# A change to a kernel

A Trainium2 kernel in Tile. Each change is traced through the code before it is run; then its result is given, and at the end why.

## The inputs

From the reference program:

~~~python
D_MODEL = 1024
BATCH = 1
SEQ = 1024
DEPTH = 1
HEAD_DIM = 64
D_SSM = D_MODEL
SSM_HEADS = D_SSM // HEAD_DIM
SSM_GROUPS = 4
SSM_STATE = 128
CONV_WIDTH = 4
CHUNK = 128
D_ATT = D_MODEL
ATT_HEADS = D_ATT // HEAD_DIM
Q_BLOCK = 128
D_MIX = D_SSM + D_ATT
D_CONV = D_SSM + 2 * SSM_GROUPS * SSM_STATE
D_IN_PROJ = D_SSM + D_CONV + SSM_HEADS + 3 * D_ATT
D_FF = 4 * D_MODEL
EPS = 1e-5
DT_MIN = 1e-3
DT_MAX = 1e-1
kernel_name = "hybrid_ssd_stickbreaking_trunk"
_first_inputs = setup_inputs
_narrow_inputs = setup_inputs
~~~

The reference program's inputs, by name, type and shape:

~~~text
x: float32 [1, 1024, 1024]
norm_mix_g: float32 [1, 1024]
w_in: float32 [1, 1024, 6160]
conv_w: float32 [1, 4, 2048]
conv_b: float32 [1, 2048]
dt_bias: float32 [1, 16]
a_log: float32 [1, 16]
d_skip: float32 [1, 16]
ssd_norm_g: float32 [1, 1024]
att_norm_g: float32 [1, 1024]
w_out: float32 [1, 2048, 1024]
norm_mlp_g: float32 [1, 1024]
w_up: float32 [1, 1024, 4096]
w_down: float32 [1, 4096, 1024]
final_norm_g: float32 [1024]
~~~

## The kernel

This version passes the check below. Parts that the changes do not touch are left out, as marked.

~~~python
from contextlib import ExitStack
import concourse.bass as bass
import concourse.tile as tile
from concourse import mybir
from concourse._compat import with_exitstack
from concourse.masks import make_identity
F32 = mybir.dt.float32
F32R = mybir.dt.float32r
AF = mybir.ActivationFunctionType
ALU = mybir.AluOpType
PSUM = bass.MemoryType.PSUM
DRAM = bass.MemoryType.DRAM
P = 128
T = 1024
D = 1024
KT = 8
NH = 16
EPS = 1e-5
NEG = -1.0e30
BIG = 30.0
NW = 4
NZ = 4
# ... lines 23 to 33 stand in the diff
    for _ in main:
        owed += ratio
        while owed >= 1.0:
            owed -= 1.0
            if next(filler, "end") == "end":
                owed = 0.0
                break
# ... lines 41 to 47 stand in the diff
    phase = ExitStack()
    banks = {}
    def psum_phase(**counts):
        phase.close()
        banks.clear()
        banks.update(counts)
        banks["pool"] = phase.enter_context(tc.tile_pool(name="ps", bufs=1, space=PSUM, reuse_waits="tile"))
    dram = ctx.enter_context(tc.tile_pool(name="dram", bufs=1, space=DRAM))
    base = ctx.enter_context(tc.tile_pool(name="base", bufs=1))
    ws = ctx.enter_context(tc.tile_pool(name="ws", bufs=2))
    def bank(tag):
        if tag == "mm":
            return psm.tile([P, 512], F32, name="ps_mm", tag="mm")
# ... lines 61 to 88 stand in the diff
            pool.tensor_tensor(out=lo, in0=raw, in1=hi.bitcast(F32), op=ALU.subtract)
        else:
            act.copy(out=hi, in_=raw)
            e = vec if where == "vec" else pool
            e.tensor_tensor(out=lo, in0=raw, in1=hi.bitcast(F32), op=ALU.subtract)
    def unit(src, where):
        parts = []
        for j in range(2):
            raw = ws.tile([P, 512], F32, name="raw", tag="raw", bufs=2)
            nc.sync.dma_start(out=raw, in_=src[:, j * 512:j * 512 + 512])
            hi = ws.tile([P, 512], F32R, name="whi", tag="whi", bufs=NW)
            lo = ws.tile([P, 512], F32R, name="wlo", tag="wlo", bufs=NW)
            split(raw, hi, lo, where)
            parts.append((hi, lo))
        return parts
# ... lines 104 to 123 stand in the diff
            act.copy(out=dh, in_=pv)
            vec.tensor_tensor(out=dl, in0=pv, in1=dh.bitcast(F32), op=ALU.subtract)
    def gemm_steps(w, hhi, hlo, half):
        ps = bank("mm")
        n = slice(half * 512, half * 512 + 512)
        for k in range(KT):
            whi, wlo = w[k // 4]
            wc = slice(k % 4 * P, (k % 4 + 1) * P)
            mm(out=ps, lhsT=whi[:, wc], rhs=hhi[:, k, n], start=(k == 0), stop=False)
            mm(out=ps, lhsT=whi[:, wc], rhs=hlo[:, k, n], start=False, stop=False)
            mm(out=ps, lhsT=wlo[:, wc], rhs=hhi[:, k, n], start=False, stop=(k == KT - 1))
            if k < KT - 1:
                yield
        return ps
    def gemm_half(w, hhi, hlo, half):
        steps = gemm_steps(w, hhi, hlo, half)
        while True:
            try:
# ... lines 142 to 167 stand in the diff
    cdn = pa.tile([P, 8, 16], F32, name="cdn")
# ... lines 169 to 176 stand in the diff
        wd = pd.tile([P, KT, 64], F32R, name="wd")
# ... lines 178 to 203 stand in the diff
        vec.reciprocal(out=t2, in_=t2)
# ... lines 205 to 243 stand in the diff
        yield
    def conv_tile(u, ch, ac):
        w = unit(wct[u], "pool")
        xp = wide("xp")
        pool.memset(xp[:, 0:3], 0.0)
        for half in range(2):
            ps = gemm_half(w, hhi, hlo, half)
            act.copy(out=xp[:, 3 + half * 512:3 + half * 512 + 512], in_=ps)
            yield
        vec.tensor_scalar(out=ac, in0=xp[:, 0:T], scalar1=convw[:, ch, 0:1], scalar2=convb[:, ch:ch + 1],
                          op0=ALU.mult, op1=ALU.add)
        for j in range(1, 4):
            vec.scalar_tensor_tensor(out=ac, in0=xp[:, j:j + T], scalar=convw[:, ch, j:j + 1], in1=ac,
                                     op0=ALU.mult, op1=ALU.add)
        yield
    made = []
    def conv_group(g):
        xb = pa.tile([P, 4, T], F32, name="xb", tag="xb", bufs=2)
        for i, ch in enumerate((2 * g, 2 * g + 1, 8 + g, 12 + g)):
            yield from conv_tile(4 * g + i, ch, xb[:, i, :])
        act.activation(out=xb, in_=xb, func=AF.Silu)
        made.append([xb[:, i, :] for i in range(4)])
        yield
    def bc4(tl, c, g):
        return tl[:, c, 4 * g:4 * g + 4].unsqueeze(2).broadcast_to([P, 4, 64])
    def ssd_group(g, xs0, xs1, bt, ct):
        xs = (xs0, xs1)
        yts = [pa.tile([P, T], F32, name="yt", tag="yt", bufs=3) for _ in range(2)]
        state = None
        for half in range(2):
# ... lines 274 to 295 left out
            for i in range(4):
# ... lines 297 to 305 left out
                pv = ps[:, 0:256].rearrange("p (h d) -> p h d", h=4)
# ... lines 307 to 333 left out
                if i % 2 == 0:
                    tp = bank("tr")
# ... lines 336 to 344 left out
                yield
        for j in range(2):
            nc.sync.dma_start(out=ysp[2 * g + j], in_=yts[j])
    def zgroup():
        zb = pa.tile([P, 4, T], F32, name="xb", tag="xb", bufs=2)
        for j in range(NZ):
            w = unit(wct[40 + j], "pool")
            for half in range(2):
                ps = gemm_half(w, hhi, hlo, half)
                act.copy(out=zb[:, j, half * 512:half * 512 + 512], in_=ps)
                yield
        act.activation(out=zb[:, 0:NZ], in_=zb[:, 0:NZ], func=AF.Silu)
        for j in range(NZ):
            yl = wide("yl")[:, 0:T]
            nc.sync.dma_start(out=yl, in_=ysp[j])
            vec.tensor_tensor(out=zb[:, j, :], in0=zb[:, j, :], in1=yl, op=ALU.mult)
            nc.sync.dma_start(out=ygt[j], in_=zb[:, j, :])
            pool.tensor_tensor(out=yl, in0=zb[:, j, :], in1=zb[:, j, :], op=ALU.mult)
# ... lines 363 to 372 stand in the diff
        for _ in dt_stage():
            for _ in range(3):
                next(cg)
    for _ in cg:
        pass
    for g in range(4):
        drive(ssd_group(g, *made[-1]), conv_group(g + 1) if g < 3 else zgroup(), 0.8)
    def make_pb():
        return tc.tile_pool(name="pb", bufs=1, side="right", reuse_waits="tile")
    pa_.close()
    pb_ = ExitStack()
    pb = pb_.enter_context(make_pb())
    sacc = pb.tile([P, T], F32, name="sacc_a")
    pool.memset(sacc, 0.0)
# ... lines 387 to 393 stand in the diff
        with tc.high_priority(offset=HP):
            for r in range(2):
                dh = st[r]["v"][:, half * 4:half * 4 + 4, 0:64]
                dl = st[r]["v"][:, half * 4:half * 4 + 4, 64:128]
                src = tv[:, :, r * 64:r * 64 + 64]
                act.copy(out=dh, in_=src)
                vec.tensor_tensor(out=dl, in0=src, in1=dh.bitcast(F32), op=ALU.subtract)
    def run_later(all_of_them=False):
        for e in list(later):
            e[0] -= 1
            if e[0] <= 0 or all_of_them:
                later.remove(e)
                e[1]()
    def qkv(hp):
        st = [{}, {}]
        for s in st:
            for nm in ("q", "kh", "kl"):
                s[nm] = pb.tile([P, T], F32R, name=nm, tag=nm, bufs=4)
# ... lines 412 to 418 stand in the diff
                with tc.high_priority(offset=HP):
                    if which == 0:
                        for r in range(2):
                            a, b = (slice(0, 64), slice(64, 128)) if r == 0 else (slice(64, 128), slice(0, 64))
                            qs = st[r]["q"]
                            act.activation(out=qs[a, n], in_=ps[a], func=AF.Copy, scale=0.125)
                            vec.scalar_tensor_tensor(out=qs[b, n], in0=ps[a], scalar=0.125, in1=qs[a, n].bitcast(F32),
                                                     op0=ALU.mult, op1=ALU.subtract)
                    elif which == 1:
                        for r in range(2):
                            a, b = (slice(0, 64), slice(64, 128)) if r == 0 else (slice(64, 128), slice(0, 64))
                            kh, kl = st[r]["kh"], st[r]["kl"]
                            act.copy(out=kh[a, n], in_=ps[a])
                            vec.tensor_tensor(out=kl[a, n], in0=ps[a], in1=kh[a, n].bitcast(F32), op=ALU.subtract)
                            for t in (kh, kl):
                                pool.tensor_scalar(out=t[b, n], in0=t[a, n].bitcast(F32), scalar1=1.0, scalar2=0.0,
                                                   op0=ALU.mult, op1=ALU.add)
# ... lines 436 to 441 left out
    class Group:
# ... lines 443 to 449 left out
        def product_qk(self, ps, c, r, i, k0, w):
            s = heads[self.hp][r]
            lq = s["q"][:, i * P:(i + 1) * P]
            mm(out=ps[:, c:c + w], lhsT=lq, rhs=s["kh"][:, k0:k0 + w], start=True, stop=False)
            mm(out=ps[:, c:c + w], lhsT=lq, rhs=s["kl"][:, k0:k0 + w], start=False, stop=True)
        def weigh(self, a, m, segments):
            end = sum(segments)
            cut = end
            for k in segments[::-1]:
                lo = cut - k
                while cut > lo:
# ... lines 461 to 463 left out
                    vec.tensor_tensor_scan(mv, mv, mv, init, ALU.mult, ALU.min)
                    cut -= w
            cut = end - 1
            while cut > 0:
                w = cut - (cut - 1) // PIECE * PIECE
                c = slice(cut - w, cut)
                vec.tensor_tensor(out=a[:, c], in0=a[:, c], in1=m[:, cut - w + 1:cut + 1], op=ALU.mult)
                cut -= w
# ... lines 472 to 517 stand in the diff
            last = b == self.g
            tp = bank("tr")
            th = pb.tile([P, 512], F32R, name="ath", tag="ath", bufs=NA)
            tl = pb.tile([P, 512], F32R, name="atl", tag="atl", bufs=NA)
            if last:
                pool.memset(th[:, 0:P].bitcast(F32), 0.0)
                pool.memset(tl[:, 0:P].bitcast(F32), 0.0)
            for jj in (1, 0):
                for e in range(2):
                    if last and jj == 1 and e == 0:
                        continue
                    o = (1 - jj) * 256 + e * P
                    a, c = self.at[r, e]
                    c += (2 * b + jj) * P
                    nc.tensor.transpose(out=tp[:, o:o + P], in_=a[:, c:c + P], identity=ident)
            o = P if last else 0
            with tc.high_priority(offset=HP):
                act.copy(out=th[:, o:], in_=tp[:, o:])
                vec.tensor_tensor(out=tl[:, o:], in0=tp[:, o:], in1=th[:, o:].bitcast(F32), op=ALU.subtract)
            self.parts[r, b] = (th, tl)
        def product(self, r, b):
            last = b == self.g
# ... lines 540 to 550 left out
        def store(self, r, yp):
            hp, g = self.hp, self.g
            rows = slice(r * 64, r * 64 + 64)
            if r == 0:
                yts[hp, g] = (pb.tile([P, 256], F32, name="yt", tag="yt", bufs=2),
                              pb.tile([P, 256], F32, name="y2", tag="y2", bufs=2))
            yt, y2 = yts[hp, g]
            with tc.high_priority(offset=HP):
                act.copy(out=y2[rows], in_=yp[64:128])
                vec.tensor_tensor(out=yt[rows], in0=yp[0:64], in1=y2[rows], op=ALU.add)
            if r == 1:
                n = slice(g * 256, g * 256 + 256)
                nc.sync.dma_start(out=ygt[8 + hp, :, n], in_=yt)
                pool.tensor_tensor(out=y2, in0=yt, in1=yt, op=ALU.mult)
                pool.tensor_tensor(out=sacc[:, n], in0=sacc[:, n], in1=y2, op=ALU.add)
    def zgate(j):
        w = unit(wct[40 + j], "pool")
        for half in range(2):
            n = slice(half * 512, half * 512 + 512)
            yl = pb.tile([P, 512], F32, name="yl", tag="half", bufs=NH2)
            nc.sync.dma_start(out=yl, in_=ysp[j, :, n])
            ps = yield from gemm_steps(w, hhi, hlo, half)
            zs = pb.tile([P, 512], F32, name="zs", tag="half", bufs=NH2)
            act.activation(out=zs, in_=ps, func=AF.Sigmoid)
            vec.tensor_tensor(out=zs, in0=ps, in1=zs, op=ALU.mult)
            pool.tensor_tensor(out=yl, in0=yl, in1=zs, op=ALU.mult)
            nc.sync.dma_start(out=ygt[j, :, n], in_=yl)
            pool.tensor_tensor(out=zs, in0=yl, in1=yl, op=ALU.mult)
            pool.tensor_tensor(out=zacc[:, n], in0=zacc[:, n], in1=zs, op=ALU.add)
            yield
    def chain(*gens):
        for g in gens:
            yield from g
    groups = []
    for hp in range(8):
        groups += [Group(hp, 1, (0, 1)), Group(hp, 0, (0, 1))]
        groups += [Group(hp, g, (r,)) for g in (2, 3) for r in range(2)]
# ... lines 588 to 594 stand in the diff
            load()
        slots = [(n, r, b) for n, gr in enumerate(groups) for r, b in gr.turns]
        nslot = len(slots) // 8
        for k in range(len(slots) + LATE):
            if k < len(slots):
                n, r, b = slots[k]
                hp, at = divmod(k, nslot)
                if at == 0:
                    if fill is not None:
                        for _ in fill:
                            run_later()
                    fill = qkv(hp + 1) if hp < 7 else chain(*[zgate(j) for j in range(NZ, 8)])
                    nfill = 48 if hp < 7 else (8 - NZ) * 16
                    done, used = 0, 0.0
                    length = (25.6 + nfill * 0.65) / nslot
                first = (r, b) == groups[n].turns[0]
# ... lines 611 to 613 left out
            else:
                parts, at = [], nslot - 1
            if k >= LATE:
                n0, r0, b0 = slots[k - LATE]
                parts.append((0.44, lambda: groups[n0].product(r0, b0)))
            used += sum(c for c, _ in parts)
            quota = min(nfill, max(done, ((at + 1) * length - used) / 0.65 / EARLY))
            had = done
            for i, (_, step) in enumerate(parts):
                step()
                while done + 0.5 < had + (quota - had) * (i + 1) / len(parts):
                    next(fill, None)
                    run_later()
                    done += 1
        for _ in fill:
            run_later()
        run_later(True)
    def token_scale(acc, r):
        ps = bank("tr")
        for tt in range(8):
            mm(out=ps[:, 2 * tt:2 * tt + 2], lhsT=acc[:, tt * P:(tt + 1) * P], rhs=ones[:, 0:2], start=True, stop=True)
# ... lines 635 to 646 stand in the diff
                n = slice(nh * 512, nh * 512 + 512)
                t = slice(tt * P, (tt + 1) * P)
                nk = len(ahl)
                for k in range(nk):
                    (ah, al), (wh, wl) = ahl[k], whl[k]
# ... lines 652 to 658 stand in the diff
                   [pb.tile([P, 8, P], F32R, name="v2", tag="v2", bufs=4).rearrange("p a b -> p (a b)")]
        pl = px if b % 2 else pc
        return [pl.tile([P, T], F32R, name=nm, tag=nm, bufs=2) for nm in ("uh", "ul", "dh", "dl")]
    def rows_unit(src, hi, lo, where):
        for j in range(2):
            c = slice(j * 512, j * 512 + 512)
# ... lines 665 to 671 stand in the diff
            rows_unit(wout[k], dh, dl, "poollo")
            whl.append((dh, dl))
# ... lines 674 to 710 stand in the diff
            st[f] = [w] + tiles4(f // 2 + 2)
        w, uh, ul = st[f][:3]
        for half in halves:
            n = slice(half * 512, half * 512 + 512)
            ps = gemm_half(w, h2hi, h2lo, half)
            rl = pc.tile([P, 512], F32, name="rl", tag="rl", bufs=2)
            sq = pc.tile([P, 512], F32, name="usq", tag="usq", bufs=2)
            act.activation(out=rl, in_=ps, func=AF.Relu)
            pool.tensor_tensor(out=sq, in0=rl, in1=rl, op=ALU.mult)
            act.activation(out=uh[:, n], in_=rl, func=AF.Square)
            vec.tensor_tensor(out=ul[:, n], in0=sq, in1=uh[:, n].bitcast(F32), op=ALU.subtract)
    NB = 16
    st = {}
    def ups(b):
        for half in range(2):
            for f in (2 * b, 2 * b + 1):
# ... lines 727 to 746 stand in the diff
        sq = pc.tile([P, D], F32, name="sq", tag="sq", bufs=2)
        ss = pc.tile([P, 1], F32, name="ss", tag="ss", bufs=4)
        r = pc.tile([P, 1], F32, name="r", tag="r", bufs=4)
        act.activation(out=sq, in_=x1[:, tt, :], func=AF.Square, accum_out=ss)
        rms_scale(ss, r)
        vec.scalar_tensor_tensor(out=sq, in0=x1[:, tt, :], scalar=r[:, 0:1], in1=gf, op0=ALU.mult, op1=ALU.mult)
        nc.sync.dma_start(out=out[tt * P:(tt + 1) * P, :], in_=sq)
    phase.close()
def pack(inputs):
    import numpy as np
    a = {k: np.asarray(v) for k, v in inputs.items()}
    def c(v):
        return np.ascontiguousarray(v)
    w = a["w_in"][0]
    def ct(lo):
        return w[:, lo:lo + 128].reshape(8, 128, 128).transpose(1, 0, 2).reshape(128, 1024)
    units = []
    for g in range(4):
        units += [1024 + 256 * g, 1024 + 256 * g + 128, 2048 + 128 * g, 2560 + 128 * g]
    for hp in range(8):
        units += [3088 + 128 * hp, 4112 + 128 * hp, 5136 + 128 * hp]
    units += [128 * j for j in range(8)]
    rows = np.repeat(a["d_skip"][0], 64).reshape(8, 128).T
    cols = np.concatenate([
        a["conv_w"][0].reshape(4, 16, 128).transpose(2, 1, 0).reshape(128, 64),
        a["conv_b"][0].reshape(16, 128).T,
# ... lines 773 to 785 stand in the diff
        "wout": c(a["w_out"][0].reshape(16, 128, 1024)),
        "wup": c(a["w_up"][0].reshape(8, 128, 32, 128).transpose(2, 1, 0, 3).reshape(32, 128, 1024)),
        "wdown": c(a["w_down"][0].reshape(32, 128, 1024)),
    }
def kernel(**inputs):
    import concourse.bacc as bacc
    from concourse.bass_utils import run_bass_kernel_spmd
    nc = bacc.Bacc("TRN2", target_bir_lowering=False, num_devices=1)
    arrays, args = {}, []
    for name, v in pack(inputs).items():
        arrays[f"in_{name}_dram"] = v
        args.append(nc.dram_tensor(f"in_{name}_dram", v.shape, mybir.dt.from_np(v.dtype), kind="ExternalInput").ap())
    args.append(nc.dram_tensor("out_0_dram", (1024, 1024), F32, kind="ExternalOutput").ap())
    with tile.TileContext(nc) as tc:
        trunk(tc, *args)
    r = run_bass_kernel_spmd(nc, [arrays], core_ids=[0])
    return r.results[0]["out_0_dram"].reshape(1, 1024, 1024)
~~~

## The check

Each version is built for the chip and then run in the instruction-level simulator with its race detector on. The run must end, and the outputs must be finite and agree with the reference within bounds. A version can fail by a data race, a semaphore race, a deadlock, NaN or inf, wrong values, a read of memory that it has not written, or a refusal by the build. The simulator fills memory that was never written with NaN and refuses most reads of bytes that still belong to an earlier tile. Tile gives a tile its slot at its first write; tiles of one tag take their slots in the order in which the code first writes them, while other ready work may be reordered; a deadlock over slots is found when the kernel is built.

## Change 1, to the kernel above

~~~diff
--- before.py
+++ after.py
@@ -23,11 +23,14 @@
 LATER = 3
 LATE = 2
 HP = 100
+NT = 2
+VT = 'a'
 MANUAL = False
 PIECE = 1024
 UNI = 1
 NA = 3
 NH2 = 3
+NB7 = 3
 EARLY = 1.0
 def drive(main, filler, ratio):
     owed = 0.0
@@ -41,7 +44,7 @@
     for _ in filler:
         pass
 @with_exitstack
-def trunk(ctx: ExitStack, tc, x, wct, wdt, cols, hcol, g_mix, g_mlp, g_fin, wout, wup, wdown, out):
+def trunk(ctx: ExitStack, tc, x, wct, wdt, cols, g_mix, g_mlp, g_fin, wout, wup, wdown, out):
     nc = tc.nc
     mm, act, vec, pool = nc.tensor.matmul, nc.scalar, nc.vector, nc.gpsimd
     psm = ctx.enter_context(tc.tile_pool(name="psm", bufs=2, space=PSUM))
@@ -61,28 +64,25 @@
         n, w = banks[tag]
         return banks["pool"].tile([P, 512 * w], F32, name=f"ps_{tag}", tag=tag, bufs=n)
     psum_phase(tr=(2, 1), a=(3, 1), b=(1, 1))
+    hp_ = ctx.enter_context(ExitStack())
+    hpool = hp_.enter_context(tc.tile_pool(name="hT", bufs=1))
+    hhi = hpool.tile([P, KT, T], F32R, name="hhi")
+    hlo = hpool.tile([P, KT, T], F32R, name="hlo")
+    zacc = hpool.tile([P, T], F32, name="zacc")
+    pa_ = ExitStack()
+    pa = pa_.enter_context(tc.tile_pool(name="pa", bufs=1, side="right", reuse_waits="tile"))
+    def wide(name):
+        return pa.tile([P, 1028], F32, name=name, tag="wide", bufs=3)
+    xq = [pa.tile([P, 4, D], F32, name="xq", tag="xb", bufs=2) for _ in range(2)]
+    g0 = wide("g0")[:, 0:D]
+    for tt in range(8):
+        nc.sync.dma_start(out=xq[tt // 4][:, tt % 4, :], in_=x[tt * P:(tt + 1) * P, :])
+        if tt == 0:
+            nc.sync.dma_start(out=g0, in_=g_mix)
+    mhalf = base.tile([P, 16], F32, name="mhalf")
+    pool.memset(mhalf, -0.5)
     ident = base.tile([P, P], F32, name="ident")
     make_identity(nc, ident)
-    colt = base.tile([P, 104], F32, name="colt")
-    nc.sync.dma_start(out=colt, in_=cols)
-    convw = colt[:, 0:64].rearrange("p (a b) -> p a b", b=4)
-    convb = colt[:, 64:80]
-    dcol, gs, ga = colt[:, 80:88], colt[:, 88:96], colt[:, 96:104]
-    hc = base.tile([16, 2], F32, name="hc")
-    nc.sync.dma_start(out=hc, in_=hcol)
-    negm = base.tile([P, P], F32, name="negm")
-    pool.memset(negm, 0.0)
-    pool.affine_select(out=negm, in_=negm, compare_op=ALU.is_gt, fill=NEG, base=0,
-                       pattern=[[-1, P]], channel_multiplier=1)
-    causal = base.tile([P, P], F32, name="causal")
-    pool.memset(causal, 1.0)
-    pool.affine_select(out=causal, in_=causal, compare_op=ALU.is_ge, fill=0.0, base=0,
-                       pattern=[[1, P]], channel_multiplier=-1)
-    ones = base.tile([P, P], F32, name="ones")
-    pool.memset(ones, 1.0)
-    rr = base.tile([P, 16], F32, name="rr")
-    ysp = dram.tile([8, P, T], F32, name="ysp")
-    ygt = dram.tile([16, P, T], F32, name="ygt")
     def split(raw, hi, lo, where):
         if where == "pool":
             pool.tensor_scalar(out=hi, in0=raw, scalar1=1.0, scalar2=0.0, op0=ALU.mult, op1=ALU.add)
@@ -104,20 +104,18 @@
     def rms_scale(ss, r):
         pool.tensor_scalar(out=r, in0=ss, scalar1=1.0 / 1024.0, scalar2=EPS, op0=ALU.mult, op1=ALU.add)
         pool.tensor_tensor(out=r, in0=r, in1=mhalf[:, : r.shape[-1]], op=ALU.pow)
-    mhalf = base.tile([P, 16], F32, name="mhalf")
-    pool.memset(mhalf, -0.5)
-    def norm_to(xt, g, hhi, hlo, tt, pl):
-        sq = pl.tile([P, D], F32, name="sq", tag="sq", bufs=2)
+    def norm_to(xt, g, hhi, hlo, tt, pl, sq, inplace=False):
         ss = pl.tile([P, 1], F32, name="ss", tag="ss", bufs=4)
         r = pl.tile([P, 1], F32, name="r", tag="r", bufs=4)
         act.activation(out=sq, in_=xt, func=AF.Square, accum_out=ss)
         rms_scale(ss, r)
-        vec.scalar_tensor_tensor(out=sq, in0=xt, scalar=r[:, 0:1], in1=g, op0=ALU.mult, op1=ALU.mult)
+        xn = xt if inplace else sq
+        vec.scalar_tensor_tensor(out=xn, in0=xt, scalar=r[:, 0:1], in1=g, op0=ALU.mult, op1=ALU.mult)
         for b in range(2):
-            ps = bank("tr")
+            ps = bank(("tr", "a")[b])
             for k in range(4):
                 kt = b * 4 + k
-                nc.tensor.transpose(out=ps[:, k * P:(k + 1) * P], in_=sq[:, kt * P:(kt + 1) * P], identity=ident)
+                nc.tensor.transpose(out=ps[:, k * P:(k + 1) * P], in_=xn[:, kt * P:(kt + 1) * P], identity=ident)
             pv = ps.rearrange("p (k t) -> p k t", k=4)
             dh = hhi[:, b * 4:b * 4 + 4, tt * P:(tt + 1) * P]
             dl = hlo[:, b * 4:b * 4 + 4, tt * P:(tt + 1) * P]
@@ -142,26 +140,29 @@
                 next(steps)
             except StopIteration as done:
                 return done.value
-    hp_ = ctx.enter_context(ExitStack())
-    hpool = hp_.enter_context(tc.tile_pool(name="hT", bufs=1))
-    hhi = hpool.tile([P, KT, T], F32R, name="hhi")
-    hlo = hpool.tile([P, KT, T], F32R, name="hlo")
-    zacc = hpool.tile([P, T], F32, name="zacc")
-    pool.memset(zacc, 0.0)
-    s0_ = ExitStack()
-    s0 = s0_.enter_context(tc.tile_pool(name="st0", bufs=1, reuse_waits="tile"))
-    def load_x(tt):
-        xt = s0.tile([P, D], F32, name="xt", tag="xt", bufs=3)
-        nc.sync.dma_start(out=xt, in_=x[tt * P:(tt + 1) * P, :])
-        return xt
-    x0 = load_x(0)
-    g0 = s0.tile([P, D], F32, name="g0")
-    nc.sync.dma_start(out=g0, in_=g_mix)
     def norms0(*tts):
         for tt in tts:
-            norm_to(x0 if tt == 0 else load_x(tt), g0, hhi, hlo, tt, s0)
-    pa_ = ExitStack()
-    pa = pa_.enter_context(tc.tile_pool(name="pa", bufs=1, side="right", reuse_waits="tile"))
+            norm_to(xq[tt // 4][:, tt % 4, :], g0, hhi, hlo, tt, pa, wide("sq")[:, 0:D], inplace=True)
+    norms0(0, 1, 2, 3)
+    colt = base.tile([P, 136], F32, name="colt")
+    nc.sync.dma_start(out=colt, in_=cols)
+    convw = colt[:, 0:64].rearrange("p (a b) -> p a b", b=4)
+    convb = colt[:, 64:80]
+    dcol, gs, ga = colt[:, 80:88], colt[:, 88:96], colt[:, 96:104]
+    negm = base.tile([P, P], F32, name="negm")
+    pool.memset(negm, 0.0)
+    pool.affine_select(out=negm, in_=negm, compare_op=ALU.is_gt, fill=NEG, base=0,
+                       pattern=[[-1, P]], channel_multiplier=1)
+    causal = base.tile([P, P], F32, name="causal")
+    pool.memset(causal, 1.0)
+    pool.affine_select(out=causal, in_=causal, compare_op=ALU.is_ge, fill=0.0, base=0,
+                       pattern=[[1, P]], channel_multiplier=-1)
+    ones = base.tile([P, P], F32, name="ones")
+    pool.memset(ones, 1.0)
+    rr = base.tile([P, 16], F32, name="rr")
+    ysp = dram.tile([8, P, T], F32, name="ysp")
+    ygt = dram.tile([16, P, T], F32, name="ygt")
+    pool.memset(zacc, 0.0)
     dtn = pa.tile([P, 8, 16], F32, name="dtn")
     acn = pa.tile([P, 8, 16], F32, name="acn")
     ecn = pa.tile([P, 8, 16], F32, name="ecn")
@@ -169,8 +170,11 @@
     dde = pa.tile([P, 8, 16], F32, name="dde")
     ast = pa.tile([64, T], F32R, name="ast")
     id2 = pa.tile([64, 16], F32R, name="id2")
-    def wide(name):
-        return pa.tile([P, 1028], F32, name=name, tag="wide", bufs=3)
+    def exp_of(dst, src, tmp):
+        act.activation(out=tmp, in_=src, func=AF.Sigmoid, scale=-1.0)
+        act.activation(out=dst, in_=src, func=AF.Sigmoid)
+        vec.reciprocal(out=tmp, in_=tmp)
+        vec.tensor_tensor(out=dst, in0=dst, in1=tmp, op=ALU.mult)
     def dt_stage():
         wr = pd.tile([P, KT, 16], F32, name="wdt_raw")
         nc.sync.dma_start(out=wr, in_=wdt)
@@ -178,26 +182,29 @@
         vec.memset(wd.bitcast(F32), 0.0)
         act.copy(out=wd[:, :, 0:16], in_=wr)
         vec.tensor_tensor(out=wd[:, :, 32:48], in0=wr, in1=wd[:, :, 0:16].bitcast(F32), op=ALU.subtract)
-        v0, t1, t2, t3 = [pd.tile([16, T], F32, name=f"dt{i}") for i in range(4)]
-        st = pd.tile([64, T], F32, name="dst")
-        pool.memset(st, 0.0)
+        vs = pd.tile([64, T], F32, name="vs")
         for half in range(2):
             n = slice(half * 512, half * 512 + 512)
             ps = bank("mm")
             for k in range(KT):
                 mm(out=ps[0:64], lhsT=wd[:, k, :], rhs=hhi[:, k, n], start=(k == 0), stop=False)
                 mm(out=ps[0:64], lhsT=wd[:, k, :], rhs=hlo[:, k, n], start=False, stop=(k == KT - 1))
-            act.copy(out=t1[:, n], in_=ps[32:48])
-            vec.scalar_tensor_tensor(out=v0[:, n], in0=ps[0:16], scalar=hc[:, 0:1], in1=t1[:, n],
-                                     op0=ALU.add, op1=ALU.add)
+            act.copy(out=vs[:, n], in_=ps[0:64])
         yield
-        pool.tensor_scalar(out=t1, in0=v0, scalar1=BIG, scalar2=None, op0=ALU.min)
-        act.activation(out=t1, in_=t1, func=AF.Exp)
+        v0, t1, t2, t3, z = [pd.tile([P, 8, 16], F32, name=f"dt{i}") for i in range(5)]
+        ps = bank("tr")
+        for c in range(8):
+            nc.tensor.transpose(out=ps[:, c * 64:(c + 1) * 64], in_=vs[:, c * P:(c + 1) * P],
+                                identity=ident[0:64, 0:64])
+        pv = ps.rearrange("p (c k) -> p c k", c=8)
+        vec.tensor_tensor(out=v0, in0=pv[:, :, 0:16], in1=colt[:, 104:120].unsqueeze(1).broadcast_to([P, 8, 16]),
+                          op=ALU.add)
+        vec.tensor_tensor(out=v0, in0=pv[:, :, 32:48], in1=v0, op=ALU.add)
+        vec.tensor_scalar(out=t1, in0=v0, scalar1=BIG, scalar2=None, op0=ALU.min)
+        exp_of(t1, t1, t2)
         vec.tensor_scalar(out=t2, in0=t1, scalar1=1.0, scalar2=None, op0=ALU.add)
         act.activation(out=t3, in_=t2, func=AF.Ln)
         vec.tensor_scalar(out=t2, in0=t2, scalar1=1.0, scalar2=None, op0=ALU.subtract)
-        dz = st[32:48]
-        z = st[0:16]
         vec.tensor_scalar(out=z, in0=t2, scalar1=0.0, scalar2=None, op0=ALU.is_equal)
         vec.tensor_tensor(out=t2, in0=t2, in1=z, op=ALU.add)
         vec.tensor_tensor(out=t3, in0=t3, in1=z, op=ALU.add)
@@ -205,39 +212,31 @@
         vec.tensor_tensor(out=t1, in0=t1, in1=t2, op=ALU.mult)
         vec.tensor_tensor(out=t1, in0=t1, in1=t3, op=ALU.mult)
         vec.tensor_scalar(out=t2, in0=v0, scalar1=BIG, scalar2=0.0, op0=ALU.subtract, op1=ALU.max)
-        vec.tensor_tensor(out=z, in0=t1, in1=t2, op=ALU.add)
-        an = pd.tile([16, 1], F32, name="an")
-        act.activation(out=an, in_=hc[:, 1:2], func=AF.Exp)
-        vec.tensor_scalar(out=t1, in0=z, scalar1=an[:, 0:1], scalar2=-1.0, op0=ALU.mult, op1=ALU.mult)
-        vec.memset(t2, 0.0)
-        for c in range(8):
-            n = slice(c * P, (c + 1) * P)
-            vec.tensor_tensor_scan(t3[:, n], t2[:, n], t1[:, n], 0.0, ALU.add, ALU.add)
-        vec.tensor_copy(out=dz, in_=t3)
+        vec.tensor_tensor(out=dtn, in0=t1, in1=t2, op=ALU.add)
+        an = pd.tile([P, 16], F32, name="an")
+        exp_of(an, colt[:, 120:136], pd.tile([P, 16], F32, name="an2"))
+        vec.scalar_tensor_tensor(out=t1, in0=dtn, scalar=-1.0, in1=an.unsqueeze(1).broadcast_to([P, 8, 16]),
+                                 op0=ALU.mult, op1=ALU.mult)
+        tf = t1.rearrange("p c k -> p (c k)")
+        ps = bank("tr")
+        mm(out=ps[:, 0:P], lhsT=causal, rhs=tf, start=True, stop=True)
+        mm(out=ps[:, P:2 * P], lhsT=ones, rhs=tf, start=True, stop=True)
+        pv = ps[:, 0:2 * P].rearrange("p (x c k) -> p x c k", x=2, c=8)
+        act.copy(out=acn, in_=pv[:, 0])
+        act.activation(out=cdn, in_=pv[:, 1], func=AF.Exp)
+        vec.tensor_tensor(out=dde, in0=pv[:, 1], in1=acn, op=ALU.subtract)
         yield
         vec.memset(ast.bitcast(F32), 0.0)
         vec.memset(id2.bitcast(F32), 0.0)
-        act.copy(out=ast[0:16], in_=t3)
-        vec.tensor_tensor(out=ast[32:48], in0=t3, in1=ast[0:16].bitcast(F32), op=ALU.subtract)
         act.copy(out=id2[0:16], in_=ident[0:16, 0:16])
         act.copy(out=id2[32:48], in_=ident[32:48, 32:48])
-        ps = bank("tr")
-        for c in range(8):
-            nc.tensor.transpose(out=ps[:, c * 64:(c + 1) * 64], in_=st[:, c * P:(c + 1) * P],
-                                identity=ident[0:64, 0:64])
-        pv = ps.rearrange("p (c k) -> p c k", c=8)
-        act.copy(out=dtn, in_=pv[:, :, 0:16])
-        act.copy(out=acn, in_=pv[:, :, 32:48])
-        al = pd.tile([32, 8, 16], F32, name="al")
-        vec.memset(al, 0.0)
-        last = t3.rearrange("h (c l) -> h c l", c=8)[:, :, P - 1:P]
-        vec.tensor_tensor(out=al[0:16], in0=last.broadcast_to([16, 8, 16]),
-                          in1=ident[0:16, 0:16].unsqueeze(1).broadcast_to([16, 8, 16]), op=ALU.mult)
-        ps = bank("tr")
-        mm(out=ps[:, 0:P], lhsT=ones[0:32, :], rhs=al.rearrange("h c k -> h (c k)"), start=True, stop=True)
-        alb = ps[:, 0:P].rearrange("p (c k) -> p c k", c=8)
-        act.activation(out=cdn, in_=alb, func=AF.Exp)
-        vec.tensor_tensor(out=dde, in0=alb, in1=acn, op=ALU.subtract)
+        for half in range(2):
+            n = slice(half * 512, half * 512 + 512)
+            ps = bank("tr")
+            for c in range(4):
+                nc.tensor.transpose(out=ps[0:16, c * P:(c + 1) * P], in_=acn[:, half * 4 + c, :], identity=ident)
+            act.copy(out=ast[0:16, n], in_=ps[0:16])
+            vec.tensor_tensor(out=ast[32:48, n], in0=ps[0:16], in1=ast[0:16, n].bitcast(F32), op=ALU.subtract)
         act.activation(out=dde, in_=dde, func=AF.Exp)
         vec.tensor_tensor(out=dde, in0=dde, in1=dtn, op=ALU.mult)
         act.activation(out=ecn, in_=acn, func=AF.Exp)
@@ -363,10 +362,8 @@
             pool.tensor_tensor(out=zacc, in0=zacc, in1=yl, op=ALU.add)
             yield
     cg = conv_group(0)
-    norms0(0, 1, 2, 3)
     next(cg)
     norms0(4, 5, 6, 7)
-    s0_.close()
     next(cg)
     next(cg)
     with tc.tile_pool(name="pd", bufs=1, reuse_waits="tile") as pd:
@@ -387,7 +384,7 @@
     heads = {}
     later = []
     def v_parts(vt, half, st):
-        tp = bank("a")[:, 0:512]
+        tp = bank(VT)
         for j in range(4):
             nc.tensor.transpose(out=tp[:, j * P:(j + 1) * P], in_=vt[:, j * P:(j + 1) * P], identity=ident)
         tv = tp.rearrange("p (j d) -> p j d", j=4)
@@ -412,7 +409,7 @@
             s["v"] = pb.tile([P, 8, P], F32R, name="v2", tag="v2", bufs=4)
         heads[hp] = st
         for which in range(3):
-            w = unit(wct[16 + 3 * hp + which], "pool")
+            w = unit(wct[16 + 3 * hp + which], "pool" if hp else "vec")
             for half in range(2):
                 n = slice(half * 512, half * 512 + 512)
                 ps = yield from gemm_steps(w, hhi, hlo, half)
@@ -472,46 +469,44 @@
         def tiles(self):
             return (pb.tile([P, T], F32, name="a", tag="a", bufs=4),
                     pb.tile([P, T], F32, name="m", tag="m", bufs=2))
+        def sigmoids(self, a, m, o, src, w):
+            act.activation(out=m[:, o:o + w], in_=src, func=AF.Sigmoid, scale=-1.0)
+            act.activation(out=a[:, o:o + w], in_=src, func=AF.Sigmoid)
+        def mask(self, d):
+            with tc.high_priority(offset=HP):
+                vec.tensor_tensor(out=d, in0=d, in1=negm, op=ALU.add)
         def short(self):
             a, m = self.tiles()
-            ps = bank("a")
             for r in range(2):
-                self.product_qk(ps, r * 512, r, 0, 0, 256)
-                self.product_qk(ps, r * 512 + 256, r, 1, 0, 256)
-            for r in range(2):
-                for o in (r * 512, r * 512 + 384):
-                    vec.tensor_tensor(out=ps[:, o:o + P], in0=ps[:, o:o + P], in1=negm, op=ALU.add)
-            pv = ps.rearrange("p (r c) -> p r c", r=2)
-            for t, sc in ((m, -1.0), (a, 1.0)):
-                tv = t[:, 0:768].rearrange("p (r c) -> p r c", r=2)
-                act.activation(out=tv[:, :, 0:P], in_=pv[:, :, 0:P], func=AF.Sigmoid, scale=sc)
-                act.activation(out=tv[:, :, P:384], in_=pv[:, :, 256:512], func=AF.Sigmoid, scale=sc)
+                ps = bank("a")
+                self.product_qk(ps, 0, r, 0, 0, 256)
+                self.product_qk(ps, 256, r, 1, 0, 256)
+                self.mask(ps[:, 0:P])
+                self.mask(ps[:, 384:512])
+                self.sigmoids(a, m, r * 384, ps[:, 0:P], P)
+                self.sigmoids(a, m, r * 384 + P, ps[:, 256:512], 256)
+                self.at[r, 0], self.at[r, 1] = (a, r * 384), (a, r * 384 + 128)
             self.weigh(a, m, (128, 256, 128, 256))
-            for r in range(2):
-                self.at[r, 0], self.at[r, 1] = (a, r * 384), (a, r * 384 + 128)
         def long(self, i):
             nk = P * (i + 1)
             a, m = self.tiles()
-            ps = bank("a")
             if len(self.rs) == 2:
                 for r in range(2):
-                    self.product_qk(ps, r * 512, r, i, 0, nk)
-                pv = ps.rearrange("p (r c) -> p r c", r=2)
-                d = pv[:, :, nk - P:nk]
-                vec.tensor_tensor(out=d, in0=d, in1=negm.unsqueeze(1).broadcast_to([P, 2, P]), op=ALU.add)
-                for t, sc in ((m, -1.0), (a, 1.0)):
-                    act.activation(out=t[:, 0:2 * nk].rearrange("p (r c) -> p r c", r=2), in_=pv[:, :, 0:nk],
-                                   func=AF.Sigmoid, scale=sc)
+                    ps = bank("a")
+                    self.product_qk(ps, 0, r, i, 0, nk)
+                    self.mask(ps[:, nk - P:nk])
+                    self.sigmoids(a, m, r * nk, ps[:, 0:nk], nk)
                 self.weigh(a, m, (nk, nk))
                 self.at[0, i - 2 * self.g], self.at[1, i - 2 * self.g] = (a, 0), (a, nk)
             else:
                 r = self.rs[0]
+                ps = bank("a")
+                self.product_qk(ps, 0, r, i, 512, max(256, nk - 512))
+                self.mask(ps[:, nk - 512 - P:nk - 512])
+                self.sigmoids(a, m, 512, ps[:, 0:nk - 512], nk - 512)
+                ps = bank("a")
                 self.product_qk(ps, 0, r, i, 0, 512)
-                self.product_qk(ps, 512, r, i, 512, max(256, nk - 512))
-                d = ps[:, nk - P:nk]
-                vec.tensor_tensor(out=d, in0=d, in1=negm, op=ALU.add)
-                for t, sc in ((m, -1.0), (a, 1.0)):
-                    act.activation(out=t[:, 0:nk], in_=ps[:, 0:nk], func=AF.Sigmoid, scale=sc)
+                self.sigmoids(a, m, 0, ps, 512)
                 self.weigh(a, m, (nk,))
                 self.at[r, i - 2 * self.g] = (a, 0)
         def turn(self, r, b):
@@ -588,7 +583,7 @@
     for _ in qkv(0):
         pass
     run_later(True)
-    psum_phase(tr=(1, 1), a=(2, 2), b=(1, 1))
+    psum_phase(tr=(NT, 1), a=(5 - NT, 1), b=(1, 1))
     fill = None
     with tc.manual_schedule(engines={nc.tensor.engine}) if MANUAL else ExitStack():
         for _, load in groups[0].loads:
@@ -635,12 +630,8 @@
         sm = base.tile([P, 8], F32, name="sm", tag="sm", bufs=2)
         act.copy(out=sm, in_=ps[:, 0:16].rearrange("p (t k) -> p t k", k=2)[:, :, 0])
         rms_scale(sm, r)
-    token_scale(zacc, rr[:, 0:8])
-    token_scale(sacc, rr[:, 8:16])
-    hp_.close()
-    px = ctx.enter_context(tc.tile_pool(name="px", bufs=1, reuse_waits="tile"))
-    x1 = px.tile([P, 8, D], F32, name="x1")
-    def accumulate(ahl, whl, store):
+    def accumulate(ahl, whl, store, lag=0):
+        late = []
         for tt in range(8):
             for nh in range(2):
                 ps = bank("a")
@@ -652,7 +643,12 @@
                     mm(out=ps, lhsT=ah[:, t], rhs=wh[:, n], start=(k == 0), stop=False)
                     mm(out=ps, lhsT=ah[:, t], rhs=wl[:, n], start=False, stop=False)
                     mm(out=ps, lhsT=al[:, t], rhs=wh[:, n], start=False, stop=(k == nk - 1))
-                store(ps, tt, n)
+                late.append((ps, tt, n))
+                if len(late) == max(1, lag):
+                    yield
+                    store(*late.pop(0))
+        for args in late:
+            store(*args)
     def tiles4(b):
         if b == 0:
             return [pb.tile([P, T], F32R, name=nm, tag=nm, bufs=4) for nm in ("q", "kh", "kl")] + \
@@ -665,7 +661,7 @@
             raw = ws.tile([P, 512], F32, name="raw", tag="raw", bufs=2)
             nc.sync.dma_start(out=raw, in_=src[:, c])
             split(raw, hi[:, c], lo[:, c], where)
-    def mix_block(b):
+    def mix_block(b, lag=0):
         ahl, whl = [], []
         for k in (2 * b, 2 * b + 1):
             ah, al, dh, dl = tiles4(b)
@@ -674,37 +670,49 @@
             g = gs[:, k:k + 1] if k < 8 else ga[:, k - 8:k - 7]
             if b == 0:
                 yl = pb.tile([P, T], F32, name="yl", tag="m", bufs=2)
+            elif b == 1:
+                yl = px.tile([P, T], F32, name="yl")
             else:
                 yl = pc.tile([P, T], F32, name="yl", tag="sq", bufs=2)
             nc.sync.dma_start(out=yl, in_=ygt[k])
             act.activation(out=ah, in_=yl, func=AF.Copy, scale=g)
             vec.scalar_tensor_tensor(out=al, in0=yl, scalar=g, in1=ah.bitcast(F32), op0=ALU.mult, op1=ALU.subtract)
             ahl.append((ah, al))
-        ro = 0 if b < 4 else 8
         def store(ps, tt, n):
-            src = x1[:, tt, n]
+            o = x1[:, tt, n]
             if b == 0:
-                if n.start == 0:
-                    xts[:] = [pb.tile([P, T], F32, name="a", tag="a", bufs=4)]
-                    nc.sync.dma_start(out=xts[0], in_=x[tt * P:(tt + 1) * P, :])
-                src = xts[0][:, n]
-            vec.scalar_tensor_tensor(out=x1[:, tt, n], in0=ps, scalar=rr[:, ro + tt:ro + tt + 1], in1=src,
-                                     op0=ALU.mult, op1=ALU.add)
-        xts = []
-        accumulate(ahl, whl, store)
+                act.copy(out=o, in_=ps)
+            elif b < 4:
+                vec.tensor_tensor(out=o, in0=ps, in1=o, op=ALU.add)
+            else:
+                vec.scalar_tensor_tensor(out=o, in0=ps, scalar=rr[:, 8 + tt:9 + tt], in1=o, op0=ALU.mult, op1=ALU.add)
+            if b == 3:
+                xt = pc.tile([P, 512], F32, name="xt", tag="usq", bufs=2)
+                nc.sync.dma_start(out=xt, in_=x[tt * P:(tt + 1) * P, n])
+                pool.scalar_tensor_tensor(out=o, in0=o, scalar=rr[:, tt:tt + 1], in1=xt, op0=ALU.mult, op1=ALU.add)
+        return accumulate(ahl, whl, store, lag)
     psum_phase(tr=(2, 1), a=(4, 1))
-    mix_block(0)
+    first = mix_block(0, 4)
+    next(first)
+    token_scale(zacc, rr[:, 0:8])
+    hp_.close()
+    px = ctx.enter_context(tc.tile_pool(name="px", bufs=1, reuse_waits="tile"))
+    x1 = px.tile([P, 8, D], F32, name="x1")
+    for _ in first:
+        pass
+    token_scale(sacc, rr[:, 8:16])
     pb_.close()
     pc = ctx.enter_context(tc.tile_pool(name="pc", bufs=1, side="right", reuse_waits="tile"))
-    for b in range(1, 8):
-        mix_block(b)
+    for b in range(1, 7):
+        for _ in mix_block(b):
+            pass
     h2hi = pc.tile([P, KT, T], F32R, name="h2hi")
     h2lo = pc.tile([P, KT, T], F32R, name="h2lo")
     gm = pc.tile([P, D], F32, name="gm", tag="gain")
     nc.sync.dma_start(out=gm, in_=g_mlp)
     def norms(*tts):
         for tt in tts:
-            norm_to(x1[:, tt, :], gm, h2hi, h2lo, tt, pc)
+            norm_to(x1[:, tt, :], gm, h2hi, h2lo, tt, pc, pc.tile([P, D], F32, name="sq", tag="sq", bufs=2))
     def up(f, halves, st):
         if f not in st:
             w = unit(wup[f], "vec")
@@ -727,20 +735,28 @@
                 up(f, (half,), st)
     def add(ps, tt, n):
         vec.tensor_tensor(out=x1[:, tt, n], in0=ps, in1=x1[:, tt, n], op=ALU.add)
-    norms(0, 1, 2, 3)
+    for i, _ in enumerate(mix_block(7)):
+        if i % 2 == 0 and 2 <= i // 2 <= NB7:
+            norms(i // 2 - 2)
+    for tt in range(max(0, NB7 - 1), 4):
+        norms(tt)
     up(0, (0,), st)
     norms(4, 5)
     up(1, (0,), st)
     norms(6, 7)
     up(0, (1,), st)
     up(1, (1,), st)
-    for b in range(NB):
-        fs = (2 * b, 2 * b + 1)
+    for b in range(NB - 1):
+        fs = [2 * b, 2 * b + 1]
         for f in fs:
             rows_unit(wdown[f], st[f][3], st[f][4], "poollo")
-        if b + 1 < NB:
-            ups(b + 1)
-        accumulate([st[f][1:3] for f in fs], [st[f][3:5] for f in fs], add)
+        ups(b + 1)
+        if b == NB - 2:
+            for f in (2 * b + 2, 2 * b + 3):
+                rows_unit(wdown[f], st[f][3], st[f][4], "poollo")
+                fs.append(f)
+        for _ in accumulate([st[f][1:3] for f in fs], [st[f][3:5] for f in fs], add):
+            pass
     gf = pc.tile([P, D], F32, name="gf", tag="gain")
     nc.sync.dma_start(out=gf, in_=g_fin)
     for tt in range(8):
@@ -773,13 +789,14 @@
         rows,
         a["ssd_norm_g"][0].reshape(8, 128).T,
         a["att_norm_g"][0].reshape(8, 128).T,
+        np.broadcast_to(a["dt_bias"][0], (128, 16)),
+        np.broadcast_to(a["a_log"][0], (128, 16)),
     ], axis=1)
     return {
         "x": c(a["x"][0]),
         "wct": c(np.stack([ct(u) for u in units])),
         "wdt": c(w[:, 3072:3088].reshape(8, 128, 16).transpose(1, 0, 2)),
         "cols": c(cols),
-        "hcol": c(np.stack([a["dt_bias"][0], a["a_log"][0]], axis=1)),
         "g_mix": c(np.broadcast_to(a["norm_mix_g"][0], (128, 1024))),
         "g_mlp": c(np.broadcast_to(a["norm_mlp_g"][0], (128, 1024))),
         "g_fin": c(np.broadcast_to(a["final_norm_g"], (128, 1024))),
~~~

### Trace

**1. Hunks in order.**
- Constants `NT=2`, `VT='a'`, `NB7=3`; `hcol` leaves the signature.
- `hT` and `pa` open early. x goes into two `xb` slots, the gain into a `wide` slot. `s0` goes, and the base constants from `colt` to `rr` move after `norms0(0..3)`.
- `norm_to` takes `sq` and `inplace`, and alternates banks `tr`/`a`.
- `colt` grows to 136 columns. `dt_stage` works as [P, 8, 16] with `exp_of` and a matmul cumsum; `ast` is filled by transposes.
- `v_parts` uses `bank(VT)`, and `qkv(0)` splits on "vec".
- `short`/`long` use one-bank `a` tiles. The phase becomes `tr=(2,1), a=(3,1), b=(1,1)`.
- `accumulate` is a generator with a lag. `mix_block` returns it, x is added at b == 3, and `px` gains `yl`.
- Block 7 interleaves norms, and the last down-projection takes four `fs`.
- `pack` adds two 16-column blocks and drops `hcol`.

**2. Start-up slots.** `wide` has three slots. First writes run g0, sq0..sq3, xp, sq4..sq7. Does holding g0 through norm 7 and xp from the first `next(cg)` starve sq? With `inplace=True`, `xn = xt`, so sq holds only the Square output and is free once that activation ends. Live at once are g0, xp and one sq, which is three. Slots come from a free pool, so g0 does not block a rotation. The third `xb` tile (`conv_group(0)`) is first written by the conv `tensor_scalar` in the third `next(cg)`. `xq[0]` was last read by norm 3's transposes, emitted earlier and depending on nothing in conv. The fourth `xb` tile follows norm 7 in the same way. No cycle.

**3. Are hhi/hlo written before being read?** The first `next(cg)` runs half 0, tokens 0..511, from norms 0..3. The second runs half 1, after `norms0(4,5,6,7)`. `mhalf`, `ident`, `g0` and `rms_scale` all precede the first norm. `zacc` is zeroed long before zgroup adds to it. Closed.

**4. dt_stage input.** `wd` is zeroed and then filled at 0:16 and 32:48, so all 64 rows of `ps[0:64]` are defined, and `vs` is copied whole. Eight [64,128] transposes fill 8×64 = 512 columns, one bank. `v0 = pv[:,:,0:16] + bias` has one PSUM and one SBUF input, then `pv[:,:,32:48]` is added. `colt[:,104:120]` is dt_bias and `120:136` is a_log: 64+16+8+8+8 = 104, plus 32 = 136. The columns match `pack`.

**5. `exp_of(t1, t1, t2)`.** Does the in-place destination damage the source? tmp takes sigmoid(-x) first, and only then does dst overwrite src. The ratio sigmoid(x)/sigmoid(-x) is exp(x). At the clamp of 30, tmp is about 9e-14 and its reciprocal is finite. Large negative x gives 0 times about 1. The log1p correction keeps its form: where t2 is 0, z makes both factors 1. Finite and correct.

**6. Cumsum.** `causal[p, j]` is 1 for j ≥ p. As lhsT it gives out[m] = the sum over k ≤ m of tf[k], the inclusive scan in each chunk, since partition is position and column is (c, k). `ones` gives chunk totals on all partitions. Both are complete start/stop groups on disjoint columns of one bank, so the second start's clearing of bits harms nothing; that agrees with the Trainium skill on PSUM. `cdn` is exp(total) and `dde` is total − acn, as before. For `ast`, four [128,16] transposes per half give [16,512]. Columns c*P of half h are chunk 4h+c, and rows 32:48 take the remainder.

**7. Generator counts.** `dt_stage` still has three yields, so `cg` advances 3 + 9 = 12 times of 13, and the rest drains. No StopIteration.

**8. Attention.** PSUM: mm 2 + tr 2 + a 3 + b 1 = 8 banks. `short`, per r: i=0 at 0:256 and i=1 at 256:512. The masks hit 0:128 and 384:512, the two diagonals. The sigmoids write r*384..+128 and then +256, totalling 768, the four segments of `weigh`. `long` with g=1: i=2 gives nk=384 and i=3 gives 512; the mask covers the last 128 and offset r*nk stays within 1024. Single-head i=4: nk=640, width 256, mask `ps[:,0:128]`, output columns 512..639, then 0..511 from the second bank. i=7: width 512, mask 384:512, output to 1024. Every column `weigh` reads is written. `v_parts` transposes 4×128 columns, which fits a one-bank `a`.

**9. Lagged block 0.** Phase: mm 2 + tr 2 + a 4 = 8. `next(first)` fills four `a` banks and yields before any store. Does the fifth tile wait for a store never issued? On resumption `store(*late.pop(0))` runs before the next `bank("a")`, so at most four are open. `token_scale(zacc)` uses `tr`, and then `hp_` closes. x1's first write waits at most for hhi/hlo/zacc readers, all emitted already and none needing an `a` slot freed by the store. `x1` and `px` are bound before the first store. After the loop three entries remain and are stored. `token_scale(sacc)` precedes `pb_.close()`.

**10. x1 values.** b=0 copies, b=1..3 add, and b=3 then forms o*rr[:,tt] + x. b≥4 adds ps*rr[:,8+tt]. That equals the old sum. All eight tt and both halves are covered. `pool.scalar_tensor_tensor` has only SBUF operands: o, xt and the [P,1] pointer, all fp32. GpSimd's PSUM ban is not touched. The Trainium skill does not say whether this engine takes this instruction; this stays a residual risk.

**11. Space, in bytes.** `px`: 32768 + 8×4096 + yl 4096 = 69632, exactly what hT held (2×32768 + 4096), so `pb` beside it faces the same total. `pc`: 8×4096 = 32768, h2 65536, gain 4096, sq 8192, rl 4096, usq 4096, ss and r 256, giving 119040. `ws`: 10×2048 = 20480. `base`: 4×512 + 544 + mhalf 64 + rr 64 + sm 64 = 2784. The sum is 211936 against about 212,800. It fits with about 900 left. The `pd` stage shrank.

**12. Block 7 and norms.** Yield i comes before store (i//2, i%2). At i=4, tokens 0 and 1 are stored and `norms(0)` runs; at i=6, `norms(1)`; afterwards 2 and 3. Only one `a` tile is pending while `norm_to` takes another of four. `yl` shares `sq` and is consumed by its scale and remainder before the norms need a slot.

**13. Tail.** b=0..13 run as before. At b=14, `ups(15)` fills the odd-side px tiles, both row pairs are split, and `accumulate` runs with nk=4 and stop at k=3. f=28,29 live in `pc` and f=30,31 in `px`, two buffers per tag each. All 32 are covered once.

**14. Weighing.** No slot cycle, missing write, wrong index or overflow follows from the lines. The riskiest new access is block 0's store into x1 over the closed hT with four `a` banks pending. `store(*late.pop(0))` ahead of the next `bank("a")` closes it. The narrow space margin and the GpSimd three-operand instruction leave some doubt. A pass is expected.

Verdict before the run: it passes the check (chance of passing: 83 in 100).

### Result

The version was refused by the build.

~~~text
ValueError: I-9710: Engine Pool is invalid for TensorScalarPtr instruction. Must be DVE. A scalar_tensor_tensor runs only on the Vector engine (DVE), and the compiler refuses the program. Use nc.vector.scalar_tensor_tensor
  line 817, in kernel: trunk(tc, *args)
  line 707, in trunk: for _ in mix_block(b):
  line 649, in accumulate: store(*late.pop(0))
  line 692, in store: pool.scalar_tensor_tensor(out=o, in0=o, scalar=rr[:, tt:tt + 1], in1=xt, op0=ALU.mult, op1=ALU.add)
~~~

## Trying a fix

Step 10 left this open as a residual risk. The message settles it: Pool is invalid for `TensorScalarPtr`, raised at line 692, the `b == 3` `pool.scalar_tensor_tensor` in `store`. The change added that line. A repair can issue it as `vec`; no other printed line uses `pool.scalar_tensor_tensor`.

~~~diff
--- before.py
+++ after.py
@@ -690,5 +690,5 @@
                 xt = pc.tile([P, 512], F32, name="xt", tag="usq", bufs=2)
                 nc.sync.dma_start(out=xt, in_=x[tt * P:(tt + 1) * P, n])
-                pool.scalar_tensor_tensor(out=o, in0=o, scalar=rr[:, tt:tt + 1], in1=xt, op0=ALU.mult, op1=ALU.add)
+                vec.scalar_tensor_tensor(out=o, in0=o, scalar=rr[:, tt:tt + 1], in1=xt, op0=ALU.mult, op1=ALU.add)
         return accumulate(ahl, whl, store, lag)
     psum_phase(tr=(2, 1), a=(4, 1))
~~~

The patched line issues the same arithmetic on the engine that the message asks for, with `o`, `rr` and `xt` all in SBUF from partition 0, so tiles, space and values stay the same. The refusal came while block 3 was being traced, so a slot deadlock or an overflow anywhere in the kernel could still have been hidden. Steps 2, 8, 9 and 11 to 13 count those without a fault, which leaves a pass likely. Chance of passing: 88 in 100.

The patched version passed the check.

The run confirms that with this line on `vec` the build accepts the kernel and the outputs agree with the reference; the patched version was not run on a chip. The patch cures the fault and adds no wait of its own. It gives up only the placement of this one rescale on Pool. No other printed line needs the same mend. The hunks that passed along with it were not tested one by one.

## Why change 1 failed

The rule comes from the build's message: a `scalar_tensor_tensor` runs only on the Vector engine. In `trunk`, `pool` is bound to `nc.gpsimd`, and only the new `if b == 3:` branch of `store` issues one there. Before the change the lines were protected because each printed `scalar_tensor_tensor` went through `vec`. The refused version is not run and makes no program.

The trace in hindsight. Step 10 went wrong. It found the very instruction and tested its operands for memory and dtype, but left open whether the engine takes it, as "a residual risk". Step 14 then expected a pass, given at 83, on top of that unresolved legality question. It named block 0's store into `x1` as the riskiest access, which was not where the version failed.

The printed code gave a warning. Every other printed `scalar_tensor_tensor` is called on `vec`: in `norm_to`, `conv_tile`, `dt_stage`, `qkv`, the `al` line of `mix_block`, the last branch of its `store` (`b` of 4 and up), and the final norm. The printed `pool` compute calls are otherwise `tensor_scalar`, `tensor_tensor`, `memset` and `affine_select`. That contrast does not prove the rule, but it marks a new pairing of engine and instruction, which deserved far more weight.

The space sum of step 11 recounts to 211936 of about 212,800 bytes, and the 12 advances of `cg` in step 7 also hold. The patched version passed, so the run showed no second fault behind the first.

To carry over. When a change issues an instruction on an engine where the kernel never issued it, check that the engine accepts that instruction, apart from the memory and dtype of its operands. `scalar_tensor_tensor` belongs on `nc.vector`, not on `nc.gpsimd`.
